# A change to a kernel

A Trainium2 kernel in raw Bass. Each change is traced through the code before it is run; then its result is given, and at the end why.

## The inputs

From the reference program:

~~~python
D_MODEL = 1024
BATCH = 1
SEQ = 512
DEPTH = 1
D_MIX = D_MODEL
ATTN_HEAD_DIM = 64
ATTN_HEADS = (D_MIX // 2) // ATTN_HEAD_DIM
ATTN_KV_HEADS = 2
ATTN_WIDTH = ATTN_HEADS * ATTN_HEAD_DIM
ATTN_KV_WIDTH = ATTN_KV_HEADS * ATTN_HEAD_DIM
WINDOW = 128
BLOCK = 128
ROPE_THETA = 10000.0
GLA_HEADS = 4
GLA_WIDTH = D_MIX - ATTN_WIDTH
GLA_DV = GLA_WIDTH // GLA_HEADS
GLA_DK = GLA_DV // 2
GLA_QK_WIDTH = GLA_HEADS * GLA_DK
GLA_GATE_RANK = 16
GLA_GATE_TAU = 16.0
GLA_CHUNK = 64
D_FF = 2816
PLE_DIM = 256
EPS = 1e-6
IN_SIZES = (ATTN_WIDTH, ATTN_KV_WIDTH, ATTN_KV_WIDTH,
            GLA_QK_WIDTH, GLA_QK_WIDTH, GLA_WIDTH, GLA_GATE_RANK, GLA_WIDTH)
D_IN = sum(IN_SIZES)
DEPTH_2 = 2
CHUNK = 64
Q_BLOCK = 128
ROPE_THETA_2 = 500000.0
ROPE_FRACTION = 4
NORM_EPS = 1e-6
N_MIXERS = 2
DIFF_HEAD_DIM = 64
DIFF_HEADS = D_MODEL // (2 * DIFF_HEAD_DIM)
DIFF_V_DIM = 2 * DIFF_HEAD_DIM
DSA_HEAD_DIM = 64
DSA_HEADS = D_MODEL // DSA_HEAD_DIM
DSA_Q_RANK = D_MODEL // 4
def setup_inputs(seed=0):
    out = dict(first_inputs(seed))
    for name, value in second_inputs(seed + 1).items():
        if name != "x":
            out[name + "_2"] = value
    return out
def setup_inputs(seed=0):
    import zlib
    import numpy as np
    out = dict(_drawn_inputs(seed))
    spreads = {}
    factors = {'q_norm': 7.131,
     'k_norm': 6.378,
     'attn_sinks': 7.237,
     'gla_b_gate': 2.745,
     'ple_gate_norm': 4.716,
     'norm_mix_2': 2.681,
     'norm_mlp_2': 2.733,
     'diff_q_norm_2': 5.074,
     'diff_k_norm_2': 5.011,
     'diff_lam_k1_2': 6.801,
     'diff_subln_2': 4.07,
     'dsa_cq_norm_2': 7.723,
     'dsa_q_norm_2': 8.0,
     'dsa_k_norm_2': 8.0}
    for name, (base, spread) in spreads.items():
        noise = np.random.default_rng([zlib.crc32(name.encode()), seed]).standard_normal(out[name].shape)
        drawn = base * np.exp(spread * noise) if base else spread * noise
        out[name] = __import__('jax').numpy.asarray(drawn.astype(out[name].dtype))
    for name, factor in factors.items():
        out[name] = (out[name] * factor).astype(out[name].dtype)
    return out
~~~

## The kernel

This version passes the check below. Parts that the changes do not touch are left out, as marked.

~~~python
from contextlib import ExitStack
import math
import numpy as np
import concourse.bass as bass
from concourse import mybir
F32 = mybir.dt.float32
F32R = mybir.dt.float32r
BF16 = mybir.dt.bfloat16
I32 = mybir.dt.int32
U8 = mybir.dt.uint8
ALU = mybir.AluOpType
ACT = mybir.ActivationFunctionType
AX = mybir.AxisListType
P = 128
# ... lines 15 to 31 left out
PAIR_UNITS = [(g, n) for g in range(KT) for n in (3, 2, 1, 0)]
# ... lines 33 to 99 left out
def plan():
    at, n = {}, 0
    for name, groups, per in (("ffn1", GROUPS1, 2), ("mix", None, 10), ("wout1", None, 4), ("ffn2", GROUPS1, 2),
                              ("gate", None, 4), ("diff", None, 12), ("wout2", None, 4),
                              ("mlp0", GROUPS2, 1), ("dsa", None, 12), ("wout3", None, 4),
                              ("mlp1", GROUPS2, 1)):
        if groups is None:
            at[name] = n
            n += per
        else:
            for g, tiles in enumerate(groups):
                at[name, g, "up"] = n
                n += per * tiles // 2
                at[name, g, "down"] = n
                n += 4
                if name == "ffn2" and g == 0:
                    at["proj"] = n
                    n += 1
    at["end"] = n
    return at
def program(nc, io, out):
    at = plan()
    NB = at["end"]
    ctx = ExitStack()
    with ctx:
        def sb(name, shape, dt=F32):
            return ctx.enter_context(nc.sbuf_tensor(name, shape, dt))
        sems = {}
        def sem(name):
            if name not in sems:
                sems[name] = ctx.enter_context(nc.semaphore(name))
            return sems[name]
        x_res = sb("x_res", [P, KT, S])
        w_raw = sb("w_raw", [P, 2, KT * BC])
        w_hi = sb("w_hi", [P, 2, KT * BC], F32R)
        w_lo = sb("w_lo", [P, 2, KT * BC], F32R)
        base = nc.sbuf_base() if callable(nc.sbuf_base) else nc.sbuf_base
        region = sb("region", [P, 4 * KT + 4, S])
        region_at = base
        KB = KT * S * 4
        def alias(name, shape, dt, offset):
            return nc.alloc_sbuf_tensor_at(name, shape, dt, offset=region_at + offset)
        xg_hi = alias("xg_hi", [P, KT, S], F32R, 0)
        xg_lo = alias("xg_lo", [P, KT, S], F32R, KB)
        h_hi = alias("h_hi", [P, KT, S], F32R, 2 * KB)
        h_lo = alias("h_lo", [P, KT, S], F32R, 3 * KB)
        free_x = alias("free_x", [P, 2 * KT, S], F32, 0)
        free_h = alias("free_h", [P, 2 * KT, S], F32, 2 * KB)
        xg2_hi, xg2_lo, h2_hi, h2_lo, free_x2, free_h2 = h_hi, h_lo, xg_hi, xg_lo, free_h, free_x
        level = alias("level", [P, 8, P], U8, 2 * KB + 14 * S * 4)
        wgu = alias("wgu", [16, 256], F32, 2 * KB + 15 * S * 4)
        rstd = alias("rstd", [P, S], F32, 4 * KB)
        rstd_tok = sb("rstd_tok", [P, NT])
        buf_a = sb("buf_a", [P, 2, S])
        buf_b = sb("buf_b", [P, 2, S])
        buf_c = sb("buf_c", [P, 2, S])
        buf_d_at = nc.sbuf_base() if callable(nc.sbuf_base) else nc.sbuf_base
        buf_d = sb("buf_d", [P, 2, S])
        ssq = alias("ssq", [P, S], F32, 4 * KB + S * 4)
        sq = alias("sq", [P, 2, S], F32, 4 * KB + 2 * S * 4)
        rs_hi = alias("rs_hi", [P, S], F32R, 4 * KB + S * 4)
        rs_part = nc.alloc_sbuf_tensor_at("rs_part", [P, 2, P], F32R, offset=buf_d_at)
        rs_sq = sb("rs_sq", [P, P])
        cos_t = sb("cos_t", [P, S])
        sin_t = sb("sin_t", [P, S])
        arena_at = nc.sbuf_base() if callable(nc.sbuf_base) else nc.sbuf_base
        arena = sb("arena", [P, 10752])
        p_hi = nc.alloc_sbuf_tensor_at("p_hi", [P, 2, S], F32R, offset=arena_at + 9728 * 4)
        p_lo = nc.alloc_sbuf_tensor_at("p_lo", [P, 2, S], F32R, offset=arena_at)
        p_raw = arena[:, 0:1024].rearrange("p (k t) -> p k t", t=S)
        kmask = nc.alloc_sbuf_tensor_at("kmask", [P, NT - 1, 2 * S], BF16, offset=arena_at + 8192 * 4)
        gains = sb("gains", [P, G_ROWS])
        gcol = sb("gcol", [P, 8])
        ident = sb("ident", [P, P])
        ident_bf = sb("ident_bf", [P, P], BF16)
        sel = sb("sel", [P, 3, 46])
        spread = sb("spread", [P, KT * P], F32R)
        rot = sb("rot", [P, P])
        inv = sb("inv", [P, 2])
        mask_bf = sb("mask_bf", [P, 5 * P], BF16)
# ... lines 180 to 185 stand in the diff
        rs_q = sb("rs_q", [P, NT, 2 * KT])
        eps_s0 = rs_q[:].rearrange("p a b -> p (a b)").rearrange("p (h j t) -> p h j t", h=2, j=NT)
        eps_rest = sm[:, 78:79]
        sm0 = sb("sm0", [P, 6, 8])
        psum = ctx.enter_context(nc.psum_tensor("psum", [P, 8, S], F32))
        bank = [psum[:, i, :] for i in range(8)]
        TILES = {"gq": 5, "gla": 4, "dq": 8, "dk": 8, "sua": 4, "sub": 4, "cq": 2, "kx": 1, "sk": 8, "sq": 8}
        def use(name, kind, v=0):
            if name in ("a2", "a3"):
                per = {"_oc": KT, "_hi": 0}.get(kind, KT * NT)
                return sem("pairs" + kind), v + (per if name == "a3" else 0)
            users = {"_hi": ("gla", "sua", "sub", "cq"), "_rot": ("gq",), "_sin": ("gq",), "_cos": ("gq",),
                     "_out": ("gq", "gla", "sua", "sub", "cq")}.get(kind, tuple(TILES))
            each = {"_rms": lambda n: 1, "_rs": lambda n: 1, "_sq": lambda n: (TILES[n] + 1) // 2,
                    "_msq": lambda n: (TILES[n] + 1) // 2}.get(kind, TILES.get)
            return sem("norm" + kind), v + sum(each(n) for n in users[:users.index(name)])
        SHARED = ("sua", "sub")
        PACK = {"dq": 0, "dk": 2, "qi": 4, "kx": 5, "sq": 6, "sk": 8}
        def packed(r):
            return sem(f"rope_in{r % 2}"), 32 * (r // 2 + 1) - (16 if r % 2 and r >= PACK["kx"] else 0)
        def turned_back(r):
            return sem(f"rope_back{r % 2}"), 32 * (r // 2 + 1)
        def rows(w, k0, nk):
            return w[P * k0:P * (k0 + nk), :].rearrange("(k p) f -> p k f", p=P)
        def wait_lo(e, c, j=0):
            e.wait_ge(sem("lo_done"), 2 * j + (c + 1))
        def load(e, c, j, src, nk=KT, cols=BC):
            if c >= 2 or not isinstance(j, int):
                e.wait_ge(sem("lo_done"), 2 * j + (c - 1))
            dst = w_raw[:, c % 2, :].rearrange("p (k f) -> p k f", f=BC)[:, 0:nk, 0:cols]
            e.dma_start(dst, src).then_inc(sem(f"landed{c % 2}"), 16)
        def used(c):
            if c == at["dsa"] + 3:
                return 2 * 2 * BC
            return KT * BC
        def hi(e, c, j=0):
            if c >= NB:
                return
            e.wait_ge(sem(f"landed{c % 2}"), 16 * j + 16 * (c // 2 + 1))
            if c >= 2:
                e.wait_ge(sem("pe_blk"), 2 * j + (c - 1))
            n = used(c)
            e.activation(w_hi[:, c % 2, 0:n], w_raw[:, c % 2, 0:n], ACT.Copy).then_inc(sem("hi_done"), 1)
        def lo(e, c, j=0):
            if c >= NB:
                return
            e.wait_ge(sem("hi_done"), 2 * j + (c + 1))
            n = used(c)
            e.tensor_tensor(w_lo[:, c % 2, 0:n], w_raw[:, c % 2, 0:n], w_hi[:, c % 2, 0:n].bitcast(F32),
                            ALU.subtract).then_inc(sem("lo_done"), 1)
        def hi_first(e, c, h):
            e.wait_ge(sem(f"landed{c}") if h else sem(f"first{c}"), 16)
            cols = slice(h * KT * BC // 2, (h + 1) * KT * BC // 2)
            ins = e.activation(w_hi[:, c, cols], w_raw[:, c, cols], ACT.Copy)
            ins.then_inc(sem("hi_done") if h else sem("hi_first"), 1)
        def lo_first(e, c, h):
            e.wait_ge(sem("hi_done") if h else sem("hi_first"), c + 1)
            cols = slice(h * KT * BC // 2, (h + 1) * KT * BC // 2)
            ins = e.tensor_tensor(w_lo[:, c, cols], w_raw[:, c, cols], w_hi[:, c, cols].bitcast(F32), ALU.subtract)
            ins.then_inc(sem("lo_done") if h else sem("lo_first"), 1)
        def hi_part(e, c, q):
            if q == 0:
                e.wait_ge(sem(f"landed{c % 2}"), 16 * (c // 2 + 1))
                e.wait_ge(sem("pe_blk"), c - 1)
            cols = slice(q * 2 * BC, (q + 1) * 2 * BC)
            ins = e.activation(w_hi[:, c % 2, cols], w_raw[:, c % 2, cols], ACT.Copy)
            ins.then_inc(sem("hi_done") if q == 3 else sem("hi_part"), 1)
        def lo_part(e, c, q):
            if q == 3:
                e.wait_ge(sem("hi_done"), c + 1)
            else:
                e.wait_ge(sem("hi_part"), q + 1)
            cols = slice(q * 2 * BC, (q + 1) * 2 * BC)
            ins = e.tensor_tensor(w_lo[:, c % 2, cols], w_raw[:, c % 2, cols], w_hi[:, c % 2, cols].bitcast(F32),
                                  ALU.subtract)
            if q == 3:
                ins.then_inc(sem("lo_done"), 1)
        def probs3(u, cc, n):
            if u == 0:
                return free_h2[:, 8 + cc, P:(n + 2) * P]
# ... lines 266 to 326 left out
        widx = sm[:, 32:64].rearrange("p (n h) -> p n h", n=NT)
        no_sinks = sm[:, 88:96]
        top8 = sm[:, 80:88]
        GN = {
            "gq": dict(tiles=[(aq[:, t, :], t, t, gcol[:, 0:1]) for t in range(4)] + [(ak, 4, 4, gains[:, G_KN:G_KN + 1])],
                       pairs=[aq[:, 0:2, :], aq[:, 2:4, :], ak.unsqueeze(1)], sel=0),
            "dq": dict(tiles=[(q2[:, t, :], q2[:, t, :], t, gcol[:, 1:2]) for t in range(KT)], sel=0,
# ... lines 334 to 343 left out
            "sua": dict(tiles=[(q2[:, t, :], t, t, gcol[:, 3:4]) for t in range(4)], sel=1,
                        pairs=[q2[:, 2 * i:2 * i + 2, :] for i in range(2)]),
            "sub": dict(tiles=[(q2[:, 4 + t, :], 4 + t, t, gcol[:, 3:4]) for t in range(4)], sel=1,
# ... lines 347 to 531 left out
        def _(pe):
# ... lines 533 to 673 left out
            def setup(g):
# ... lines 675 to 679 left out
                mm(bank[6][:, 0:1], arena[:, 2048:2176], sm[:, 64:65])
                mm(bank[6][:, 1:2], arena[:, 2176:2304], sm[:, 64:65])
                mm(bank[6][:, 8:16], mean[0:8, :], sm[0:8, 66:74]).then_inc(sem("lam_mm"), 1)
# ... lines 683 to 909 left out
            def pairs_attention(name, dsa, early=False):
                units = MASK_UNITS if dsa else PAIR_UNITS
                def score_bank(u, cc):
                    return bank[2 * ((u + 1) % 2) + cc]
                def scores(u):
                    g, n = units[u]
                    w = (n + 1) * P
                    if u >= 2:
                        pe.wait_ge(*use(name, "_exp", u - 1))
# ... lines 919 to 939 left out
                def transposes(u):
                    g, n = units[u]
                    pe.wait_ge(*use(name, "_exp" if dsa else "_prob", u + 1))
# ... lines 943 to 1009 left out
                if not dsa:
                    pe.wait_ge(*use(name, "_exp", len(units)))
# ... lines 1012 to 1015 left out
            def first_pair(t):
                if t == 2:
                    pe.wait_ge(sem("evac"), c + 11)
                    pairs_attention("a2", False, early=True)
            tok_blk(c + 11, mid=lambda t: rope_turn(3) if t == 3 else None, a=xg(4), after=first_pair,
                    two_done=sem("v_two"))
            pairs_attention("a2", False)
# ... lines 1023 to 1029 left out
            pe.wait_ge(*use("a2", "_oc", 7))
# ... lines 1031 to 1198 left out
        def _(act):
# ... lines 1200 to 1254 left out
            def sqrt_table():
                a(sm[:, 70:71], eps[:], ACT.Sqrt)
# ... lines 1257 to 1285 left out
            def setup(g):
# ... lines 1287 to 1289 left out
                a(sm[:, 74:76], bank[6][:, 0:2], ACT.Exp).then_inc(sem("lam_exp"), 1)
                tables(0)
            act.wait_ge(sem("memsets"), 1)
            a(sm[:, 70:71], eps[:], ACT.Copy)
# ... lines 1294 to 1303 left out
            def a1_exp(u):
                so = 16 * (u % 2)
# ... lines 1306 to 1308 left out
                for i in range(4):
                    a(a1_p(u)[:, i // 2, (i % 2) * 256:(i % 2 + 1) * 256],
                      bank[a1_bank(u) + i // 2][:, (i % 2) * 256:(i % 2 + 1) * 256], ACT.Exp,
                      bias=sm[:, so + 4 + i:so + 5 + i], accum_out=sm[:, so + 8 + i:so + 9 + i])
                a(sm[:, so + 12:so + 16], sm[:, so + 12:so + 16], ACT.Exp).then_inc(sem("a1_exp"), 1)
# ... lines 1314 to 1445 left out
            def pairs_attention(name, dsa):
                units = MASK_UNITS if dsa else PAIR_UNITS
                def exp(u):
                    w, so = (units[u][1] + 1) * P, 8 * (u % (4 if dsa else 8))
# ... lines 1450 to 1452 left out
                    for cc in range(2):
                        g, n = units[u]
                        row = probs3(u, cc, n) if dsa else free_h2[:, 8 + cc, 0:w] if u == 0 else free_x2[:, 2 * (u % 3) + cc, 0:w]
                        last = a(row, bank[2 * ((u + 1) % 2) + cc][:, 0:w], ACT.Exp,
                                 scale=rs_q[:, n, 2 * g + cc:2 * g + cc + 1] if dsa else 1.0,
                                 bias=sm[:, so + cc:so + cc + 1],
                                 accum_out=sums3[:, u // NT % 2, 2 * (u % NT) + cc:2 * (u % NT) + cc + 1] if dsa else
                                 sm[:, so + 2 + cc:so + 3 + cc])
                    last.then_inc(use(name, "_exp")[0], 1)
# ... lines 1462 to 1513 left out
            pairs_attention("a2", False)
# ... lines 1515 to 1566 left out
            def uq_tile(t):
# ... lines 1568 to 1574 left out
                ins = a(q2[:, t, :], pair_bank(c + 7, t), ACT.Copy, scale=gcol[:, 2:3])
# ... lines 1576 to 1621 left out
        def _(dve):
            chain = [0]
            def link(ins):
                chain[0] += 1
                ins.then_inc(sem("dve_chain"), 1)
                dve.wait_ge(sem("dve_chain"), chain[0])
            def tt(o, x, y, op):
                return dve.tensor_tensor(o, x, y, op)
            def stt(o, x, s_, y, op0, op1):
                return dve.scalar_tensor_tensor(out=o, in0=x, scalar=s_, in1=y, op0=op0, op1=op1)
# ... lines 1632 to 1635 left out
            def fin(p, t):
                dve.wait_ge(sem("xg_hi_done"), 8 * p + t + 1)
                stt(xg(p)[1][:, t, :], x_res[:, t, :], ngain(p, t), xg(p)[0][:, t, :].bitcast(F32),
                    ALU.mult, ALU.subtract).then_inc(sem("xg_done"), 1)
            def stats(p):
                dve.wait_ge(sem("rms"), p + 1)
                link(dve.reciprocal(rstd[:], rstd[:]))
                if p in (1, 4, 6):
                    link(dve.reciprocal(rstd_tok[:], rstd_tok[:]))
# ... lines 1645 to 1655 left out
            def residual(c, i, scale, p_next):
# ... lines 1657 to 1659 left out
                for m in range(2):
                    t = 2 * i + m
                    last = stt(x_res[:, t, :], two(c + i, m), scale, x_res[:, t, :], ALU.mult, ALU.add)
# ... lines 1663 to 1672 left out
            def ffn(name, groups, p, gated, scale, p_next, between=None, before_down=None, in_down=None):
                hid_hi, hid_lo = hidden(p)
                stats(p)
                for g, tiles in enumerate(groups):
# ... lines 1677 to 1689 left out
                    def square_pair(j, first=False):
                        if first:
                            lo(dve, c + 2, j)
                        for s_ in range(2):
                            evac_scaled(c + s_, buf_b, j)
                            dve.wait_ge(sem("evac"), 2 * j + (c + s_ + 1))
                            stt(buf_d[:], buf_b[:], 0.0, buf_b[:], ALU.max, ALU.mult).then_inc(sem("hmul"), 1)
# ... lines 1697 to 1718 left out
            def rs_clear():
                link(dve.memset(rs_hi[:].bitcast(F32), 0.0))
            def gn_rsqrt(name):
                dve.wait_ge(*use(name, "_rms", 1))
                if name != "sua":
                    link(dve.reciprocal(rs_sq[:], rs_sq[:]))
# ... lines 1725 to 1728 left out
                else:
                    link(ins)
                link(tt(rs_part[:, 1, :], rs_sq[:], rs_part[:, 0, :].bitcast(F32), ALU.subtract))
# ... lines 1732 to 1736 left out
            def sua_seed():
                dve.wait_ge(*use("a2", "_ptc", 22))
                ts(sua_stat, sua_stat, eps_rest, None, ALU.add).then_inc(use("sua", "_rms")[0], 1)
                dve.wait_ge(*use("sua", "_rms", 1))
                link(ts(rs_sq[:].bitcast(I32), sua_stat.bitcast(I32), -0.5, 1597463007.0, ALU.mult, ALU.add))
            def sua_newton():
                t = buf_d[:, 1, 0:P]
                link(tt(t, rs_sq[:], rs_sq[:], ALU.mult))
                link(stt(t, t, -0.5, sua_stat, ALU.mult, ALU.mult))
                link(stt(rs_sq[:], t, 1.5, rs_sq[:], ALU.add, ALU.mult))
            def gn_scale(name, i):
# ... lines 1748 to 1752 left out
                else:
                    ins = stt(o, spread_bank(name, i), g, z, ALU.mult, ALU.mult)
# ... lines 1755 to 1797 left out
            def angles(k):
                dve.wait_ge(sem("pos_mm"), k + 1)
                ang, turns, r = buf_a[:, 0, :], buf_a[:, 1, :], buf_b[:, 0, :]
                link(ts(ang, bank[7], 1024.0, inv[:, k:k + 1], ALU.mult, ALU.mult))
                link(ts(turns, ang, 1 / TWO_PI, ROUND, ALU.mult, ALU.add))
                link(ts(turns, turns, -ROUND, None, ALU.add))
                left, src = TWO_PI, ang
                for _ in range(3):
                    part = few_bits(left)
                    link(stt(r, turns, -part, src, ALU.mult, ALU.add))
                    left, src = left - part, r
                link(stt(r, turns, -left, r, ALU.mult, ALU.add))
                link(ts(sin_t[:], r, 3.1415925, -3.1415925, ALU.min, ALU.max))
                link(stt(cos_t[:], sin_t[:], -1.0, sin_t[:], ALU.mult, ALU.max))
                ts(cos_t[:], cos_t[:], -1.0, math.pi / 2, ALU.mult, ALU.add).then_inc(sem("angles"), 1)
            def setup(g):
                if g == 1:
                    dve.wait_ge(sem("lam_exp"), 1)
                    link(ts(no_sinks, bank[6][:, 8:16], -1024.0, None, ALU.mult))
                    link(tt(gcol[:, 4:5], sm[:, 75:76], sm[:, 74:75], ALU.subtract))
                    link(ts(gcol[:, 4:5], gcol[:, 4:5], -LAM_INIT, None, ALU.add))
# ... lines 1819 to 1825 left out
                link(dve.tensor_copy(mask_bf[:], arena[:, 0:5 * P]))
                tt(sm[:, 64:65], gains[:, G_LQ:G_LQ + 1], gains[:, G_LK:G_LK + 1], ALU.mult)
                ts(sm[0:8, 66:74], ident[0:8, 0:8], gains[0:8, G_SINK:G_SINK + 1], None, ALU.mult).then_inc(sem("lam_prod"), 1)
# ... lines 1829 to 1840 left out
            def all_gains():
                for i, g in enumerate((G_QN, G_DQ, G_SQ)):
                    ts(gcol[:, i:i + 1], gains[:, g:g + 1], HD ** -0.5, None, ALU.mult)
                link(ts(gcol[:, 3:4], gains[:, G_SUB:G_SUB + 1], 1.0 - LAM_INIT, None, ALU.mult))
# ... lines 1845 to 1869 left out
            stt(buf_c[:], buf_a[:], -1.0, buf_a[:], ALU.mult, ALU.max).then_inc(sem("gate_abs"), 1)
# ... lines 1871 to 1873 left out
            link(tt(buf_b[:], buf_b[:], buf_c[:], ALU.subtract))
# ... lines 1875 to 1917 left out
            link(last)
# ... lines 1919 to 1926 left out
            def a1_max(h):
                so = 16 * (h % 2)
                dve.wait_ge(sem("a1_s"), h + 1)
                link(dve.tensor_reduce(sm[:, so:so + 4],
# ... lines 1931 to 1933 left out
                low = sm[:, so + 4:so + 8].rearrange("p (a b) -> p a b", b=2)
                link(stt(low, sm[:, so:so + 4].rearrange("p (a b) -> p a b", b=2), -1.0, sink, ALU.mult, ALU.min))
                tt(sm[:, so + 12:so + 16].rearrange("p (a b) -> p a b", b=2), low, sink, ALU.subtract).then_inc(sem("a1_m"), 1)
            def a1_norm(h):
                so = 16 * (h % 2)
                dve.wait_ge(sem("a1_exp"), h + 1)
                link(tt(sm[:, so + 8:so + 12], sm[:, so + 8:so + 12], sm[:, so + 12:so + 16], ALU.add))
                link(dve.reciprocal(sm[:, so + 8:so + 12], sm[:, so + 8:so + 12]))
                pv = a1_p(h).rearrange("p a (b k) -> p (a b) k", k=2 * P)
                tt(pv, pv, sm[:, so + 8:so + 12].unsqueeze(2).to_broadcast([P, 4, 2 * P]), ALU.mult).then_inc(sem("a1_prob"), 1)
# ... lines 1944 to 2000 left out
            for h in range(4):
# ... lines 2002 to 2004 left out
                stt(gla_o[:, h, :], bank[4 + h], gains[:, G_GLA:G_GLA + 1], gog[:, h, :], ALU.mult, ALU.mult).then_inc(sem("gla_oc"), 1)
            gn_split("gla", h_hi, h_lo)
            for i in range(4):
                residual(at["wout1"], i, 1.0, 2)
            def p_split():
                dve.wait_ge(sem("p_hi"), 1)
                dve.tensor_tensor(p_lo[:], p_raw, p_hi[:].bitcast(F32), ALU.subtract).then_inc(sem("p_lo"), 1)
            def embed(g):
                if g == 0:
                    lo(dve, at["proj"] + 2)
                    dve.wait_ge(sem("p_in"), 32)
                    dve.tensor_copy(pos_row, arena[0:1, 1024:1536].bitcast(I32)).then_inc(sem("pos_f32"), 1)
            def embed_down(g, i):
                if g != 1:
                    return
                if i == 0:
                    dve.wait_ge(sem("emb_rms"), 1)
                    link(dve.reciprocal(emb_rms, emb_rms))
                if i < 2:
                    for t in range(4 * i, 4 * i + 4):
                        last = stt(emb[:, t, :], emb[:, t, :], gains[:, G_PLE + t:G_PLE + t + 1], emb_rms, ALU.mult, ALU.mult)
                    link(last)
                if i == 2:
                    angles(1)
            ffn("ffn2", GROUPS1, 2, True, 0.5, 3, between=embed, before_down=p_split, in_down=embed_down)
            stats(3)
            c = at["gate"]
            for i in range(4):
                evac_scaled(c + i, buf_a)
                dve.wait_ge(sem("sig"), i + 1)
                ei, si = emb[:, 2 * i:2 * i + 2, :], sig[:, 2 * i:2 * i + 2, :]
                link(tt(ei, ei, si, ALU.mult))
                for t in (2 * i, 2 * i + 1):
                    tt(x_res[:, t, :], x_res[:, t, :], emb[:, t, :], ALU.add).then_inc(sem("ple_x"), 1)
                if i < 3:
                    lo(dve, c + 2 + i)
                for t in (2 * i, 2 * i + 1):
                    fin(4, t)
                if i == 3:
                    lo(dve, c + 2 + i)
            c = at["diff"]
            stats(4)
            rs_clear()
            for i in range(4):
                evac_scaled(c + i, q2[:, 2 * i:2 * i + 2, :])
                lo(dve, c + 2 + i)
            gn_rsqrt("dq")
            dve.wait_ge(sem("tables"), 2)
            for i in range(4):
                evac_scaled(c + 4 + i, k2[:, 2 * i:2 * i + 2, :])
                lo(dve, c + 6 + i)
                for t in (range(4), range(4, 8), (), ())[i]:
                    gn_scale("dq", t)
                if i in (1, 2):
                    rope(i - 1)
            gn_rsqrt("dk")
            link(dve.tensor_copy(eps_rest, eps[:]))
            for n in range(NT):
                dve.memset(sm[32 * n:32 * n + 8, 78:79], 0.0)
            for i in range(3):
                evac_tok(c + 8 + i, v2, i * BC)
                lo(dve, c + 10 + i)
                for t in (range(4), range(4, 8), ())[i]:
                    gn_scale("dk", t)
                if i == 1:
                    rope(2)
            def v_first(turn):
                dve.wait_ge(sem("v_two"), turn)
                for t in (0, 1):
                    last = ts(v2[:, t, 3 * BC:4 * BC], two(c + 11, 0)[:, t * BC:(t + 1) * BC], rstd_tok[:, t:t + 1], None, ALU.mult)
                last.then_inc(sem("v_rows"), 1)
            def pairs_attention(name, dsa, between=None, early=False):
                units = MASK_UNITS if dsa else PAIR_UNITS
                def smax(u):
                    g, n = units[u]
                    w, so, b = (n + 1) * P, 8 * (u % (4 if dsa else 8)), 2 * ((u + 1) % 2)
                    dve.wait_ge(*use(name, "_s", u + 1))
                    ins = dve.tensor_reduce(sm[:, so:so + 2], psum[:, b:b + 2, 0:w], AX.X, ALU.max, negate=True)
                    if dsa:
                        link(ins)
                        ins = tt(sm[:, so:so + 2], sm[:, so:so + 2], rs_q[:, n, 2 * g:2 * g + 2], ALU.mult)
# ... lines 2086 to 2094 stand in the diff
                        dve.wait_ge(*use(name, "_t", u - 1))
                    stt(d, p1, sm[:, so + 4:so + 5], p0, ALU.mult, ALU.add).then_inc(use(name, "_prob")[0], 1)
                    if u % NT == NT - 1:
                        g = u // NT
                        s0 = sm[:, 32 * (g % 2):32 * (g % 2) + 32].rearrange("p (j e) -> p j e", e=8)[:, :, 2:3].to_broadcast([P, NT, 2])
                        stt(eps_s0[:, g // 4, :, 2 * (g % 4):2 * (g % 4) + 2], s0, eps[:], s0, ALU.mult, ALU.mult).then_inc(sem("eps_s0"), 1)
                def recips(q):
                    dve.wait_ge(*use(name, "_exp", NT * q + 4))
                    dve.reciprocal(recip3[:, q % 2, :], sums3[:, q % 2, :]).then_inc(sem("a3_recip"), 1)
                def divide(q):
                    dve.wait_ge(*use(name, "_pv", NT * q + 4))
                    dve.wait_ge(sem("a3_rows"), q + 1)
                    if q >= 2:
                        dve.wait_ge(*use(name, "_oc", q - 1))
                    tt(buf_c[:, q % 2, :], bank[6], buf_d[:, q % 2, :], ALU.mult).then_inc(sem("a3_raw"), 1)
                def out_tile(g):
                    dve.wait_ge(*use(name, "_hi", g + 1))
                    n, g0 = 1 + g // 2, 4 * (g % 2)
                    part = slice(n * P, (n + 1) * P)
                    tt(h2_lo[:, g0:g0 + 4, part], buf_c[:, g % 2, :].rearrange("p (a q) -> p a q", q=P),
                       h2_hi[:, g0:g0 + 4, part].bitcast(F32), ALU.subtract).then_inc(use(name, "_oc")[0], 1)
                if early:
                    smax(0)
                    return
                if not dsa:
                    norm(0)
                    rope_add(3)
                smax(1)
                for u, (g, n) in enumerate(units):
                    if not dsa and u:
                        norm(u)
                    if dsa and u % NT == 2:
                        recips(u // NT)
                    if u + 2 < len(units):
                        smax(u + 2)
                    if dsa and u % NT == 0 and u:
                        divide(u // NT - 1)
                    if between:
                        between(u)
                    if dsa and u % NT == 1 and u > NT:
                        out_tile(u // NT - 1)
                if dsa:
                    divide(len(units) // NT - 1)
                    out_tile(len(units) // NT - 1)
            v_first(1)
            pairs_attention("a2", False, early=True)
            rope_sin(3)
            dve.wait_ge(sem("pe_blk"), c + 12)
            def in_a2(u):
                if u in (3, 5, 7, 9):
                    lo_part(dve, c + 13, u // 2 - 1)
                if u == 23:
                    sua_seed()
                if u in (24, 25, 26):
                    sua_newton()
                if u == 27:
                    gn_rsqrt("sua")
            pairs_attention("a2", False, between=in_a2)
            gn_split("sua", h2_hi, h2_lo, rsqrt=False)
            gn_split("sub", h2_hi, h2_lo)
            for i in range(4):
                residual(at["wout2"], i, 1.0, 5)
            ffn("mlp0", GROUPS2, 5, False, 1.0, 6)
            c = at["dsa"]
            stats(6)
            rs_clear()
            def halves(n, v):
                return v.rearrange("p (a k) -> p a k", a=2) if n == 3 else v
            def score_row(n):
                row = index_score[n]
                return (row, row[:, 1, P:2 * P]) if n == 3 else (row[:, 0:(n + 1) * P], row[:, n * P:(n + 1) * P])
            def index_sum(n, between=None):
                w = (n + 1) * P
                sc, last = score_row(n)
                for hh in range(8):
                    u = 8 * (n - 1) + hh
                    dve.wait_ge(sem("dot_relu"), u + 1)
                    if hh == 0:
                        ts(sc, halves(n, buf_c[:, u % 2, 0:w]), widx[:, n, 0:1], None, ALU.mult).then_inc(sem("dot_acc"), 1)
                    else:
                        dve.wait_ge(sem("dot_acc"), u)
                        stt(sc, halves(n, buf_c[:, u % 2, 0:w]), widx[:, n, hh:hh + 1], sc, ALU.mult, ALU.add).then_inc(sem("dot_acc"), 1)
# ... lines 2177 to 2179 left out
                link(tt(last, last, chunk_mask, ALU.add))
# ... lines 2181 to 2228 left out
            link(dve.tensor_copy(w_hi[:, (c + 8) % 2, KT * BC // 2:KT * BC], w_raw[:, (c + 8) % 2, KT * BC // 2:KT * BC]))
# ... lines 2230 to 2252 left out
            dve.reciprocal(rs_q[:], bank[4][:, P:2 * P].rearrange("p (n r) -> p n r", r=32)[:, :, 0:16]).then_inc(sem("rs_q"), 1)
            take(2, 2)
            def first_max(h):
# ... lines 2256 to 2259 left out
                link(dve.tensor_reduce(m, heads8(bank0(h)), AX.X, ALU.max, negate=True))
# ... lines 2261 to 2263 left out
            def first_norm(h):
                dve.wait_ge(sem("n0_exp"), h + 1)
                r = sm0[:, 3 * h + 2, :]
                link(dve.reciprocal(r, sm0[:, 3 * h + 1, :]))
                tt(heads8(p0[h]), heads8(p0[h]), r.unsqueeze(2).to_broadcast([P, 8, P]), ALU.mult).then_inc(sem("n0_prob"), 1)
            def first_lo(h):
                dve.wait_ge(sem("n0_hi"), h + 1)
                tt(h2_lo[:, 4 * h:4 * h + 4, 0:P], bank[6 + h].rearrange("p (a q) -> p a q", q=P),
                   h2_hi[:, 4 * h:4 * h + 4, 0:P].bitcast(F32), ALU.subtract).then_inc(sem("n0_oc"), 1)
            first_max(0)
            take(2, 2)
            first_norm(0)
            first_max(1)
            take(2, 4)
            first_norm(1)
            first_lo(0)
            take(2, 16)
            mask(2)
            take(3, 1)
            v_first(2)
            take(3, 1)
            pairs_attention("a3", True, early=True)
            take(3, 1)
            def top(u):
                if u == 1:
                    dve.wait_ge(sem("kmask_done"), 2)
                    first_lo(1)
                if u < 12:
                    take(3, 1)
                if u == 12:
                    take(3, 16)
                    mask(3)
            pairs_attention("a3", True, between=top)
            dve.wait_ge(sem(f"landed{(c + 15) % 2}"), 16 * ((c + 15) // 2 + 1))
            for i in range(4):
                residual(at["wout3"], i, 1.0, 7)
            ffn("mlp1", GROUPS2, 7, False, 1.0, None)
            for i, (src, m, cols) in enumerate(last_outs):
                dve.wait_ge(sem("out_mm"), i + 1)
                tt(x_res[:, KT - 2 + m, cols], src, x_res[:, KT - 2 + m, cols], ALU.add).then_inc(sem("out_sum"), 1)
        @block.gpsimd
        def _(pool):
            def add_squares(ready, done, r0, d0, dst):
                for t in range(1, KT):
                    pool.wait_ge(sem(ready), r0 + t + 1)
                    if t == 1:
                        ins = pool.tensor_tensor(dst, sq[:, 0, :], sq[:, 1, :], ALU.add)
                    else:
                        pool.wait_ge(sem(done), d0 + t - 1)
                        ins = pool.tensor_tensor(dst, dst, sq[:, t % 2, :], ALU.add)
                    ins.then_inc(sem(done), 1)
            def fin(p):
                add_squares("sq_done", "ssq_done", 8 * p, 7 * p, ssq[:])
            def gq_cos():
                for i in range(5):
                    pool.wait_ge(*use("gq", "_nrm", i + 1))
                    if i >= 2:
                        pool.wait_ge(*use("gq", "_out", i - 1))
                    pool.tensor_tensor(buf_c[:, i % 2, :], buf_a[:, i % 2, :], cos_t[:], ALU.mult).then_inc(use("gq", "_cos")[0], 1)
            def pack_cos(r):
                pool.wait_ge(sem("rope_rot"), r + 1)
                pool.tensor_tensor(buf_a[:, r % 2, :], buf_a[:, r % 2, :], cos_t[:], ALU.mult).then_inc(sem("rope_cos"), 1)
            def gla_q(q, q_raw, e):
                pool.wait_ge(sem("gla_e"), e)
                pool.tensor_tensor(q, q, q_raw, ALU.mult).then_inc(sem("gla_q"), 1)
            def level_q(l, e):
                gla_q(odd(ql[l], l), blocks(flat(gq), l)[:, :, 1, :], e)
            fin(0)
            fin(1)
            pool.wait_ge(sem("tables"), 1)
            gq_cos()
            gla_q(qx1, gq, 1)
            level_q(0, 2)
            gla_q(qx2, gq[:, :, 256:512], 3)
            level_q(1, 4)
            level_q(2, 5)
            gla_q(qx3, gq[:, :, 384:512], 7)
            level_q(5, 8)
            pool.wait_ge(sem("pe_blk"), at["mix"] + 10)
            pool.memset(free_x[:, 10:15, :], 0.0).then_inc(sem("gla_clear"), 1)
            for l, e in ((3, 9), (4, 10), (6, 11)):
                level_q(l, e)
            fin(2)
            add_squares("emb_sq", "emb_ssq", 0, 0, emb_sum)
            fin(3)
            fin(4)
# ... lines 2350 to 2355 stand in the diff
                pack_cos(r)
            def lo_parts(c):
                pool.wait_ge(sem("hi_done"), c + 1)
                pool.wait_ge(sem("lo_done"), c)
                pool.wait_ge(sem(f"landed{(c + 1) % 2}"), 16 * ((c + 1) // 2 + 1))
                for q in range(4):
                    part = slice(q * S, (q + 1) * S)
                    last = pool.tensor_tensor(w_lo[:, c % 2, part], w_raw[:, c % 2, part], w_hi[:, c % 2, part].bitcast(F32),
                                              ALU.subtract)
                last.then_inc(sem("lo_done"), 1)
            for b in range(10, 14):
                lo_parts(at["dsa"] + b)
            fin(7)
INPUTS = ["x", "p", "ffn1_norm", "ffn1_w_gate", "ffn1_w_up", "ffn1_w_down", "mix_norm", "w_in", "q_norm", "k_norm",
          "attn_sinks", "gla_w_gate_up", "gla_b_gate", "gla_out_norm", "w_out", "ffn2_norm", "ffn2_w_gate", "ffn2_w_up",
          "ffn2_w_down", "ple_gate_norm", "ple_w_gate", "ple_w_proj", "ple_norm", "positions_2", "norm_mix_2",
          "norm_mlp_2", "mlp_w1_2", "mlp_w2_2", "diff_w_in_2", "diff_q_norm_2", "diff_k_norm_2", "diff_lam_q1_2",
          "diff_lam_k1_2", "diff_lam_q2_2", "diff_lam_k2_2", "diff_subln_2", "diff_w_out_2", "dsa_w_in_2",
          "dsa_cq_norm_2", "dsa_w_uq_2", "dsa_w_uq_idx_2", "dsa_q_norm_2", "dsa_k_norm_2", "dsa_w_out_2"]
def kernel(**inputs):
    import concourse.bacc as bacc
    from concourse.bass_utils import run_bass_kernel_spmd
    nc = bacc.Bacc("TRN2", target_bir_lowering=False, num_devices=1)
    arrays, io = {}, {}
    given = {name: np.ascontiguousarray(inputs[name]) for name in INPUTS if name not in GAIN_ROWS}
    given["x"] = np.ascontiguousarray(inputs["x"].reshape(S, D).T)
    given["p"] = np.ascontiguousarray(inputs["p"].reshape(S, 2 * P).T)
    given["gains"] = gain_columns(inputs)
    for name, a in {**given, **constants()}.items():
        arrays["in_" + name] = a
        io[name] = nc.dram_tensor("in_" + name, a.shape, mybir.dt.from_np(a.dtype), kind="ExternalInput").ap()
    out = nc.dram_tensor("out_0", (D, S), F32, kind="ExternalOutput").ap()
    program(nc, io, out)
    r = run_bass_kernel_spmd(nc, [arrays], core_ids=[0])
    return np.ascontiguousarray(r.results[0]["out_0"].T).reshape(1, S, D)
~~~

## The check

Each version is built for the chip and then run in the instruction-level simulator with its race detector on. The run must end, and the outputs must be finite and agree with the reference within bounds. A version can fail by a data race, a semaphore race, a deadlock, NaN or inf, wrong values, a read of memory that it has not written, or a refusal by the build. The simulator fills memory that was never written with NaN and refuses most reads of bytes that still belong to an earlier tile.

## Change 1, to the kernel above

~~~diff
--- before.py
+++ after.py
@@ -180,6 +180,7 @@
         mean = sb("mean", [P, P])
         eps = sb("eps", [P, 1])
         one = sb("one", [P, 1])
+        minus_one = sb("minus_one", [P, 1])
         sm = sb("sm", [P, 96])
         sums3 = sb("sums3", [P, 2, 8])
         recip3 = sb("recip3", [P, 2, 8])
@@ -2086,9 +2087,7 @@
                     ins.then_inc(use(name, "_m")[0], 1)
                 def norm(u):
                     w, so = (units[u][1] + 1) * P, 8 * (u % 8)
-                    dve.wait_ge(*use(name, "_exp", u + 1))
-                    link(dve.reciprocal(sm[:, so + 5:so + 6], sm[:, so + 3:so + 4]))
-                    link(stt(sm[:, so + 4:so + 5], sm[:, so + 2:so + 3], gcol[:, 4:5], sm[:, so + 5:so + 6], ALU.mult, ALU.mult))
+                    dve.wait_ge(sem("a2_factor"), u + 1)
                     p0, p1 = (free_x2[:, 2 * (u % 3) + cc, 0:w] if u else free_h2[:, 8 + cc, 0:w] for cc in range(2))
                     d = free_x2[:, 6 + u % 2, 0:w]
                     if u >= 2:
@@ -2350,6 +2349,16 @@
             pool.wait_ge(sem("tables"), 2)
             for r in range(4):
                 pack_cos(r)
+            pool.memset(minus_one[:], -1.0).then_inc(sem("minus_one"), 1)
+            pool.wait_ge(sem("minus_one"), 1)
+            def factor(u):
+                so = 8 * (u % 8)
+                pool.wait_ge(*use("a2", "_exp", u + 1))
+                pool.tensor_tensor(sm[:, so + 5:so + 6], sm[:, so + 3:so + 4], minus_one[:], ALU.pow).then_inc(sem("a2_recip"), 1)
+                pool.wait_ge(sem("a2_recip"), u + 1)
+                pool.tensor_scalar(sm[:, so + 4:so + 5], sm[:, so + 5:so + 6], sm[:, so + 2:so + 3], gcol[:, 4:5], ALU.mult, ALU.mult).then_inc(sem("a2_factor"), 1)
+            for u in range(len(PAIR_UNITS)):
+                factor(u)
             fin(5)
             fin(6)
             for r in range(4, 10):
~~~

### Trace

1. Hunks in order.
   - Hunk 1 adds an SBUF tensor `minus_one` of [P, 1] fp32.
   - Hunk 2 takes three lines out of VectorE's `norm(u)`: the wait on `_exp` u+1, a linked reciprocal into `sm[so+5]` and a linked `stt` into `sm[so+4]`. In their place is `dve.wait_ge(sem("a2_factor"), u + 1)`.
   - Hunk 3 gives GpSimd, after `pack_cos(0..3)` and before `fin(5)`, a memset of `minus_one` and 32 calls of `factor(u)`. Each computes `sm[so+5] = sm[so+3] ** -1`, then `sm[so+4] = sm[so+5] * sm[so+2] * gcol[4]`. New semaphores are `minus_one`, `a2_recip` and `a2_factor`.

2. Space. With KT=8, S=512, NT=4, and BC=256 (`lo_parts` covers KT*BC as 4*S), the bytes per partition are:
   - x_res 16384, the three w tensors 49152, region 73728, rstd_tok 16, buf_a to buf_d 16384: 155664.
   - rs_sq 512, cos and sin 4096, arena 43008: 203280.
   - gcol 32, ident 512, ident_bf 256, sel 552, spread 4096, rot 512, inv 8, mask_bf 1280: 210528.
   - mean 512, eps and one 8, sm 384, sums3 and recip3 128, rs_q 256, sm0 192: 212008.

   A limit of about 208 KiB is about 212,800, so about 800 remain before `gains`. Its row count is left out; the named inputs suggest something under 100 columns, below 400 bytes. Four bytes, or 32 if padded, should fit, though the exact limit and padding are not printed.

3. Names. Does a semaphore called `minus_one` clash with the tensor of that name? The kernel already has both `sb("rs_q", ...)` and `sem("rs_q")`, so the two live in separate namespaces. The total semaphore count cannot be formed from the printed lines.

4. Operands. All operands of the new GpSimd instructions are in SBUF, [P, 1], fp32; none is in PSUM, which GpSimd cannot touch. The two pointer scalars share a dtype. The Trainium skill does not say whether GpSimd's `tensor_tensor` takes `ALU.pow`; nothing printed forbids it, and this remains a residual risk. The argument order (out, in, scalar1, scalar2, op0, op1) agrees with the way `ts` is used.

5. Values. `sm[so+3]` is the accumulated exponential sum of the second map, with a negated maximum as bias, so it is positive and of order 1 or more. Power -1 gives its reciprocal. The old line gave s0 * gcol4 * (1/s1); the new gives (1/s1) * s0 * gcol4, which differs only in rounding. `gcol[:, 4:5]` is written and linked in `setup(1)`, long before `_exp` 1: that count follows VectorE's `_m` increments, so GpSimd sees the final value.

6. First trip, u=0. The memset increments `minus_one`, and GpSimd waits for 1 before reading it. `factor(0)` waits `use("a2","_exp",1)`, which is `("pairs_exp", 1)`. ACT's `last.then_inc` comes after both accumulations. The power increments `a2_recip` to 1, the multiply waits for 1, and `a2_factor` becomes 1. The same-engine read after write is therefore closed by a semaphore, not by queue order.

7. Can this start deadlock? VectorE's `norm(0)` now needs GpSimd past `pack_cos(3)`, which needs `rope_rot` 4. `rope_turn(3)` is in the `mid` of `tok_blk(c + 11, ...)`, and VectorE waits `pe_blk` c+12 before the main loop, so that block is already finished. `rope_sin(3)` also precedes `norm(0)`. `rope_add(3)` follows `norm(0)`, but `pack_cos(3)` waits only on `rope_rot`. No cycle appears.

8. Middle trip, u=8, slot 0. GpSimd overwrites `sm[4:6]`. Might VectorE still be reading `sm[4]` for u=0? `factor(8)` waits `_exp` 9, which needs `smax(8)`. VectorE issues that after `norm(6)`, hence far after the `stt` of unit 0. VectorE is strict FIFO, and PE also consumed `_prob` 1 in `transposes(0)` long before `scores(8)`. The order holds.

9. The reverse hazard: ACT's `exp(8)` writes `sm[2:4]`, which GpSimd read in `factor(0)`. `smax(8)` follows `norm(6)`, whose wait was `a2_factor` 7; that covers `factor(0)` to `factor(6)`. Since `exp(8)` depends on that maximum, the overwrite comes after the read.

10. What went with the removed lines? The `_exp` wait also ordered the reads of `p0`, `p1` and the later `s0` read in `eps_s0`. GpSimd increments `a2_factor` to u+1 only after waiting `_exp` u+1, so VectorE inherits that order. At u=3, `a2_factor` 4 implies `_exp` 4, and columns 2, 10, 18 and 26 are complete.

11. The removed links were also VectorE self-waits. Does a remaining read rely on them? Each new `norm(u)` still gets a round trip through ACT that covers VectorE up to `smax(u)`. The `stt` takes its scalar from GpSimd under a semaphore and writes `d`, guarded by the `_t` wait. `eps_s0` reads only ACT's sums and the old `eps`. The `sua_newton` and `lo_part` lines carry their own links or waits, and `rope_add` is left out. Probability rows reused by `exp(u+3)` come after `smax(u+3)`, behind the `stt` of unit u on the FIFO engine; ACT's own waits are left out.

12. Last trip, u=31, slot 7. `factor(31)` takes `a2_recip` and `a2_factor` to 32, and `norm(31)` waits for 32. Each count has one incrementing engine, so no wait can be met by a foreign increment. GpSimd then reaches `fin(5)`, whose squares belong to the state after `wout2`, which itself needs the attention finished. The delay blocks nobody. Later reuse of `sm[32:64]` as `widx` follows the last `norm`.

13. Weighing. No ordering fault or cycle emerged. The riskiest new access is GpSimd's write of `sm[so+4]` eight units later against VectorE's scalar read; it is closed by `pool.wait_ge(*use("a2", "_exp", u + 1))` through `smax(u+8)`. The remaining doubt is the builder's acceptance of `pow` on GpSimd, with a smaller doubt about space. The forecast is a pass.

Verdict before the run: it passes the check (chance of passing: 82 in 100).

### Result

The version passed the check. It also gave the right result on a Trainium2 chip.

## Why change 1 passed

A near version deadlocked:

~~~text
DeadlockException: Deadlock detected!
simulate(): machine quiescent with 47 timeline(s) still parked — deadlock:
  core 0 I-10665: parked on SemWait { wait: SyncWait { sync_type: semaphore, id: 231, ant_name: Some("pairs_m"), wait_mode: sem_ge_imm, wait_value: Some(2), wait_reg: None }, receive_overhead_ns: 8 }
  core 0 I-13046: parked on SemWait { wait: SyncWait { sync_type: semaphore, id: 243, ant_name: Some("a2_factor"), wait_mode: sem_ge_imm, wait_value: Some(1), wait_reg: None }, receive_overhead_ns: 7 }
[cut]
~~~

From that version to this one:

~~~diff
--- before.py
+++ after.py
@@ -2354,5 +2354,5 @@
             def factor(u):
                 so = 8 * (u % 8)
-                pool.wait_ge(sem("a2_exp"), u + 1)
+                pool.wait_ge(*use("a2", "_exp", u + 1))
                 pool.tensor_tensor(sm[:, so + 5:so + 6], sm[:, so + 3:so + 4], minus_one[:], ALU.pow).then_inc(sem("a2_recip"), 1)
                 pool.wait_ge(sem("a2_recip"), u + 1)
~~~

The weakest point is the new hand-over between three engines: ACT's sums go to GpSimd, and GpSimd's factor goes to VectorE. Each wait must name a semaphore that some instruction increments.

ACT signals each unit with `last.then_inc(use(name, "_exp")[0], 1)`. For "a2", `use` returns `sem("pairs" + kind), v`, so the real name is `pairs_exp`. The line `pool.wait_ge(*use("a2", "_exp", u + 1))` waits on that name.

The near version waited on `sem("a2_exp")`. `sem()` creates any name on demand, and no printed line increments that one. GpSimd would therefore stop in `factor(0)`; its own parked entry is not among the printed lines.

The message shows `a2_factor` parked at 1, which is `norm(0)`'s wait on VectorE. VectorE issues `smax(1)` only after `norm(0)`, so `pairs_m` stays at 1, and the wait for 2 is likely ACT's for unit 1.

Slot reuse also holds. `smax(8)` follows `norm(6)`, whose wait for `a2_factor` 7 implies that `factor(0)` has read its sums before `exp(8)` overwrites slot 0. The deciding rule, that a wait needs an increment of the same semaphore, comes from the code, and the message bears it out.

The trace in hindsight. Step 6 decided it: it resolved `use("a2","_exp",1)` to `("pairs_exp", 1)` and matched it to ACT's increment, exactly the line in which the near version differs. Step 7 ruled out a cycle through `rope_rot`. Recounted, the 212008 bytes, the roughly 800 left, `smax(8)` after `norm(6)`, columns 2, 10, 18, 26 and the 32 units all hold.



The result settles the open doubts about `pow` on GpSimd and about space: the build took both, and the chip's result was right. ACT's own waits, `rope_add`, the row count of `gains` and the total of semaphores rested on left-out lines, as the trace said.

To carry over. When work moves to another engine and its wait is rewritten, resolve the semaphore through the helper that the producer uses, and find the increment of that very name; a name created on demand hides a wait that nothing can meet.
